# A change to a kernel

A Trainium2 kernel in raw Bass. Each change is traced through the code before it is run; then its result is given, and at the end why.

## The inputs

From the reference program:

~~~python
D_MODEL = 1024
BATCH = 1
SEQ = 1024
DEPTH = 1
CHUNK = 64
LEFT_CHUNKS = 8
BAND = (LEFT_CHUNKS + 1) * CHUNK
ATT_HEADS = 8
ATT_HEAD_DIM = 64
ATT_WIDTH = ATT_HEADS * ATT_HEAD_DIM
MAX_REL_DIST = 128
SGU_CHUNK = 128
SGU_GROUPS = 4
SGU_WIDTH = 512
SGU_GROUP_DIM = SGU_WIDTH // SGU_GROUPS
N_BRANCHES = 2
IN_WIDTH = 3 * ATT_WIDTH + 2 * SGU_WIDTH + N_BRANCHES * D_MODEL
D_FF = -(-(8 * D_MODEL) // (3 * 256)) * 256
EPS = 1e-6
_first_inputs = first_inputs
_narrow_inputs = first_inputs
D_PLE = 256
M_HEADS = 4
M_HEAD_DIM = 128
M_WIDTH = M_HEADS * M_HEAD_DIM
M_CONV = 5
M_CHUNK = 64
N_GATE = 4 * M_HEADS
A_HEADS = 8
A_KV_HEADS = 2
A_HEAD_DIM = 64
A_WIDTH = A_HEADS * A_HEAD_DIM
A_KV_WIDTH = A_KV_HEADS * A_HEAD_DIM
A_GROUP = A_HEADS // A_KV_HEADS
WINDOW = 128
A_BLOCK = 128
MIX_WIDTH = M_WIDTH + A_WIDTH
IN_WIDTH_2 = 4 * M_WIDTH + N_GATE + A_WIDTH + 2 * A_KV_WIDTH
D_FF_2 = ((-(-8 * D_MODEL // 3) + 255) // 256) * 256
ALPHA = (2 * DEPTH) ** 0.25
KW = 16
def setup_inputs(seed=0):
    out = dict(first_inputs(seed))
    for name, value in second_inputs(seed + 1).items():
        if name != "x":
            out[name + "_2"] = value
    for name, value in third_inputs(seed + 2).items():
        if name != "x":
            out[name + "_3"] = value
    return out
def setup_inputs(seed=0):
    import zlib
    import numpy as np
    out = dict(_drawn_inputs(seed))
    spreads = {}
    factors = {'conv_b_2': 35.832}
    for name, (base, spread) in spreads.items():
        noise = np.random.default_rng([zlib.crc32(name.encode()), seed]).standard_normal(out[name].shape)
        drawn = base * np.exp(spread * noise) if base else spread * noise
        out[name] = __import__('jax').numpy.asarray(drawn.astype(out[name].dtype))
    for name, factor in factors.items():
        out[name] = (out[name] * factor).astype(out[name].dtype)
    return out
~~~

## The kernel

This version passes the check below. Parts that the changes do not touch are left out, as marked.

~~~python
from contextlib import ExitStack, contextmanager
import numpy as np
import concourse.bass as bass
from concourse import mybir
F32 = mybir.dt.float32
F32R = mybir.dt.float32r
ALU = mybir.AluOpType
ACT = mybir.ActivationFunctionType
P = 128
TOK = 1024
HALF = 512
D = 1024
KT = D // P
TT = TOK // P
# ... lines 15 to 19 left out
        self.q_t, self.k_t, self.v_tok, self.v_t, self.scores = q_t, k_t, v_tok, v_t, scores
        self.probs, self.probs_t, self.total, self.bias = probs, probs_t, total, bias
class Turns:
# ... lines 23 to 28 left out
    def next(self, name):
        self.base[name] = self.base.get(name, 0) + 1
        return self.count(name)
# ... lines 32 to 39 left out
    def loop(self, times, **per):
        first, turn, block = dict(self.base), self.turn, self.block
        with self.engine.Fori(0, times) as i:
            self.reg, self.per = i, per
            yield i
        self.reg, self.per = None, {}
        for name in {*self.base, *first}:
            grown = self.base.get(name, 0) - first.get(name, 0)
            assert grown == per.get(name, 0), (name, grown, per.get(name, 0))
            self.base[name] = first.get(name, 0) + grown * times
        assert (self.turn - turn) % 2 == 0 and (self.block - block) % 2 == 0
class Chain:
    def __init__(self, engine, sem):
        self.engine, self.sem, self.n, self.waited = engine, sem, 0, 0
# ... lines 54 to 66 left out
PARAMS = [("norm_mix", 8), ("b_gate", 16), ("norm_ffn", 8), ("norm_final", 8),
          ("heads", 52), ("gate_b", 1), ("sink", 8),
# ... lines 69 to 78 left out
TAPS = 5
# ... lines 80 to 86 left out
STEP_HALVES = 2 * PRODUCTS + 4
BEGUN = 3
FREE_BEHIND_PAIR = (-1, 0, 1, 1, 2, 3, 4)
# ... lines 90 to 96 stand in the diff
PLAIN_1 = BEHIND_0 - MIXED_0
PLAIN_2 = PLAIN_1 + BEHIND_1 - MIXED_1
PLAIN_3 = PLAIN_2 + BEHIND_2 - MIXED_2
HALVES_0 = PRODUCTS * EARLY_PAIRS
SUMS_0 = 4 * EARLY_PAIRS
HALVES_1 = HALVES_0 + STEP_HALVES * STEPS + 4
HALVES_2 = HALVES_1 + STEP_HALVES * STEPS
# ... lines 104 to 111 stand in the diff
CONV_TAPS = 31
REACH = CONV_TAPS // 2
GLU_PAR = CONV_TAPS + 3
# ... lines 115 to 119 left out
def keys_1(p):
# ... lines 121 to 129 left out
def mixer_program(nc, x_t, blocks, n_blocks, params, consts, bias_1, bias_2, bias_3, sgu_rows, sgu_w, p_t,
                  out_t):
    with ExitStack() as ctx:
        def at(name, kib, shape, dtype=F32):
            return nc.alloc_sbuf_tensor_at(name, shape, dtype, offset=RESERVED + int(kib * 1024))
        ctx.enter_context(nc.sbuf_tensor("arena", [P, 52 * 1024 - 256], F32))
# ... lines 136 to 147 left out
        rstd = at("rstd", 188, [P, TOK])
        normed = at("normed", 192, [P, 2, TOK])
        out_rows = at("out_rows", 24, [P, KT, TOK])
        def attention_buffers(base, kib, probs_kib, bias_kib, bias_width):
            return Buffers(
                q_t=at(base + "q_t", kib, [P, TOK]), k_t=at(base + "k_t", kib + 4, [P, TOK]),
                v_tok=at(base + "v_tok", kib + 8, [P, TT, P]), v_t=at(base + "v_t", kib + 12, [P, TOK]),
# ... lines 155 to 157 left out
                bias=at(base + "bias", bias_kib, [P, 2, bias_width]))
        band = attention_buffers("band_", 88, 152, 190, ATT_BIAS_1)
# ... lines 160 to 172 left out
        act_g = at("act_g", 120, [P, TOK])
        hid = at("hid", 124, [P, TOK])
        first_root = at("first_root", 196, [P, TOK])
# ... lines 176 to 184 left out
        two_stages = at("two_stages", 128, [P, 2, 2, TOK])
        x22_stage = at("x22_stage", 176, [P, QUARTER, HALF])
        last_sum = at("last_sum", 186, [P, HALF])
# ... lines 188 to 193 stand in the diff
        last_part_hi = at("last_part_hi", 80, [P, TOK], F32R)
        last_part_lo = at("last_part_lo", 84, [P, TOK], F32R)
        gate_rows = at("gate_rows", 120, [P, TOK])
# ... lines 197 to 213 left out
        before = at("before", 193.75, [64, TT])
# ... lines 215 to 228 left out
        local.q_t = at("local_queries", 124, [P, TOK])
        local.k_t = conv_in[:, 1, 4:TOK + 4]
# ... lines 231 to 238 left out
        near = Buffers(
            q_t=at("near_q_t", 140.625, [P, TOK]), k_t=at("near_k_t", 144.625, [P, TOK]),
            v_tok=at("near_v_tok", 148.625, [P, TT, P]), v_t=at("near_v_t", 156.625, [P, TOK]),
            scores=at("near_scores", 164.625, [P, 2, 2, 384]), probs=at("near_probs", 152.625, [P, 2, 2, 384]),
            probs_t=at("near_probs_t", 158.625, [P, 2, 2, 3, P]), total=at("near_att_sum", 172.625, [P, TOK]),
            bias=at("near_bias", 188.625, [P, 2, N_BIAS_3]))
# ... lines 245 to 248 left out
        q_bias = at("q_bias", 203.6875, [P, HEAD_PAIRS])
# ... lines 250 to 257 left out
        y_conv = at("y_conv", 24, [P, CONV_TILES, TOK])
        y_root = at("y_root", 40, [P, CONV_TILES, TOK])
        g_hi = at("g_hi", 56, [P, CONV_TILES, TOK], F32R)
# ... lines 261 to 266 stand in the diff
        acc_all = ctx.enter_context(nc.psum_tensor("acc", [P, 4 * TOK], F32))
        acc = [acc_all[:, s * TOK:(s + 1) * TOK] for s in range(2)]
        turned = [acc_all[:, 2 * TOK + b * HALF:2 * TOK + (b + 1) * HALF] for b in range(3)]
        att_out = acc_all[:, 2 * TOK + 3 * HALF:4 * TOK]
        def sem(name):
            return ctx.enter_context(nc.semaphore(name))
# ... lines 273 to 277 left out
        const_in, x_back, bias_in, sgu_in = sem("const_in"), sem("x_back"), sem("bias_in"), sem("sgu_in")
        mask_in, p_in, group_in, stored = sem("mask_in"), sem("p_in"), sem("group_in"), sem("stored")
        rows_ready, hi_ready, lo_ready = sem("rows_ready"), sem("hi_ready"), sem("lo_ready")
# ... lines 281 to 284 left out
        exp_done, p_ready, first_scored = sem("exp_done"), sem("p_ready"), sem("first_scored")
        turned_full, turned_copied, pv_done = sem("turned_full"), sem("turned_copied"), sem("pv_done")
# ... lines 287 to 300 left out
        row_hi, prod_full, snapped, joined = sem("row_hi"), sem("prod_full"), sem("snapped"), sem("joined")
        gate_scaled, x_staged, first_in = sem("gate_scaled"), sem("x_staged"), sem("first_in")
        ple_out, ple_loaded, gate_taken, gate_used = sem("ple_out"), [sem("ple_loaded_0"), sem("ple_loaded_1")], sem("gate_taken"), sem("gate_used")
# ... lines 304 to 309 stand in the diff
        def col(name, k=0):
            return par[:, COL[name] + k:COL[name] + k + 1]
        block = ctx.enter_context(nc.Block())
# ... lines 313 to 324 left out
        def pass_acc(t, turns=1):
            for _ in range(turns):
                t.next(f"acc{t.turn % 2}")
                t.turn += 1
        def await_all_taken(e, t):
            for s in range(2):
                e.wait_ge(acc_free[s], t.count(f"acc{s}"))
        def take_block(pe, t):
            pe.wait_ge(w_split, t.next("block"))
            t.block += 1
            return (t.block - 1) % 2
# ... lines 336 to 338 left out
        def product(pe, t, pieces, fresh, parts_from=None, begun=None):
            s = claim(pe, t)
            last = len(pieces) - 1
            for n, (slot, tile, hi, lo) in enumerate(pieces):
                if parts_from is not None:
                    pe.wait_ge(lo_ready, parts_from + n + 1)
                for m, (w, part) in enumerate(((w_hi, hi), (w_hi, lo), (w_lo, hi))):
                    for half in range(2):
# ... lines 347 to 351 left out
                        elif begun is not None and n == 0 and m == 0 and half == 0:
# ... lines 353 to 356 left out
        def feature_block(pe, t, parts_from=None, begun=None):
            slot = take_block(pe, t)
            product(pe, t, [(slot, k, x_hi[:, k, :], x_lo[:, k, :]) for k in range(KT)], begun is None, parts_from, begun)
# ... lines 360 to 402 left out
        def turn_tiles(pe, t, source):
            s = claim(pe, t)
            for i in range(TT):
                ins = pe.transpose(acc[s][:, i * P:(i + 1) * P], source[:, i * P:(i + 1) * P], ident[:, :])
            ins.then_inc(acc_full[s], 1)
            take_turn(pe, t)
# ... lines 409 to 428 left out
        def split_hi(act, t, source, hi):
            act.activation(hi, source, ACT.Copy).then_inc(hi_ready, 1)
            t.next("hi_ready")
        def split_lo(dve, t, source, hi, lo, offset=None):
            dve.wait_ge(hi_ready, t.next("hi_ready"))
# ... lines 434 to 493 left out
        def norm_tensor(pe, t, idle, centre=False, held=False, beside=None, release=False):
# ... lines 495 to 518 left out
        def inverse_root(act, ch, out, source, eps, scale=1.0):
# ... lines 520 to 522 left out
        def squares(act, t, k, source, offset=0.0):
            if k >= 2:
                act.wait_ge(square_used, t.next("square_used"))
            act.activation(square[:, k % 2, :], source, ACT.Square, bias=offset).then_inc(squared, 1)
# ... lines 527 to 534 left out
        def norm_scalar(act, t, ch, mode, centre=False, rows=False, eps="eps6", beta=None,
# ... lines 536 to 552 left out
            elif not summed:
                if not rows and t.some("acc0"):
                    await_all_taken(act, t)
                    act.wait_ge(hi_ready, t.count("hi_ready"))
# ... lines 557 to 567 left out
            inverse_root(act, ch, rstd[:, :], acc[s], eps).then_inc(acc_free[s], 1)
            if beside is not None:
                beside(2)
            for k in range(KT):
# ... lines 572 to 576 left out
                if mode == "hold":
                    squares(act, t, k, row, col(beta, k))
                    if k % 2 == 0:
                        act.activation(h[:, k, :], row, ACT.Identity, bias=col(beta, k)).then_inc(hi_ready, 1)
# ... lines 581 to 584 left out
                if mode == "keep" and beta is not None:
                    for out, made in ((h[:, k, :], kept), (x_hi[:, k, :], hi_ready)):
                        act.activation(out, row, ACT.Identity, scale=ALPHA, bias=small[:, 16 + k:17 + k]).then_inc(made, 1)
# ... lines 588 to 592 left out
                else:
                    act.activation(x_hi[:, k, :], row, ACT.Identity, bias=col(beta, k)).then_inc(hi_ready, 1)
# ... lines 595 to 629 left out
        def norm_vector(dve, t, ch, mode, gain, centre=False, rows=False, summed=False, beta=None, beside=None):
# ... lines 631 to 645 left out
            for k in range(KT + 1):
                if k < KT:
                    if k >= 2 and k % 2 == 0 and mode == "hold":
                        dve.wait_ge(hi_ready, t.next("hi_ready"))
# ... lines 650 to 675 left out
            if mode == "hold":
                dve.wait_ge(hi_ready, t.next("hi_ready"))
# ... lines 678 to 689 left out
        def att_tensor(pe, t, a, keys, next_block=True, joint=False, sink=0, beside=None, idle=(0, 0)):
# ... lines 691 to 694 left out
            def score(p):
                first, count, _ = keys(p)
# ... lines 697 to 716 left out
            def turn_probs(p):
# ... lines 718 to 722 left out
                for side in range(2):
                    pe.wait_ge(p_ready, t.next("p_ready"))
                    for _ in range(0 if p == 0 or values_first else 2 if side and keys(p - 1)[1] > HALF else 1):
                        pe.wait_ge(turned_copied, t.next("turned_copied"))
                    for c in range(min(4, -(-count // P))):
                        ins = turn(side, side, c, c)
                    ins.then_inc(turned_full, 1)
                if count > HALF:
                    for side in range(2):
                        ins = turn(2, side, 4, side)
                    ins.then_inc(turned_full, 1)
            def weigh_values(p):
                first, count, _ = keys(p)
                tiles = -(-count // P)
                if p == TT - 1 or values_first:
                    for _ in range(3 if count > HALF else 2):
                        pe.wait_ge(turned_copied, t.next("turned_copied"))
# ... lines 740 to 745 left out
                if p % 4 == 3:
                    ins.then_inc(pv_done, 1)
# ... lines 748 to 770 left out
        def joint_vector(dve, t, ch, a, keys, limits, sink):
            def take_scores(p):
                _, count, bias_at = keys(p)
# ... lines 774 to 782 left out
            def norm_probs(p):
                count, own = keys(p)[1], 8 * (p % 2)
                for _ in range(2):
                    dve.wait_ge(exp_done, t.next("exp_done"))
                ch.link(dve.reciprocal(small[:, own + 4:own + 6], small[:, own + 2:own + 4]))
                ch.sync()
                for side in range(2):
                    probs = a.probs[:, p % 2, side, sink:sink + count]
                    dve.tensor_scalar(probs, probs, small[:, own + 4 + side:own + 5 + side], None, ALU.mult)\
                       .then_inc(p_ready, 1)
# ... lines 793 to 797 left out
        def att_vector(dve, t, ch, a, keys):
            def take_scores(p):
                _, count, bias_at = keys(p)
                slots = [await_acc(dve, t) for _ in range(2)]
                ch.link(dve.memset(small[:, 60:61], 3e38))
                ch.sync()
                for side, s in enumerate(slots):
                    dve.tensor_tensor_reduce(
                        out=a.scores[:, side, 0:count], in0=acc[s][:, 0:count],
                        in1=a.bias[:, side, bias_at:bias_at + count], scale=-1.0,
                        scalar=small[:, 60:61], op0=ALU.add, op1=ALU.min,
                        accum_out=small[:, side:side + 1]).then_inc(acc_free[s], 1)
            def norm_probs(p):
                count = keys(p)[1]
                for side in range(2):
                    dve.wait_ge(exp_done, t.next("exp_done"))
# ... lines 814 to 816 left out
                    dve.tensor_scalar(probs, probs, small[:, 4 + side:5 + side], None, ALU.mult).then_inc(p_ready, 1)
            for p in range(TT + 1):
                if p >= 1:
                    norm_probs(p - 1)
                if p < TT:
# ... lines 822 to 828 stand in the diff
                    own = 8 * (p % 2)
                    if side == 0:
                        act.wait_ge(first_scored, t.next("first_scored"))
# ... lines 832 to 835 left out
                    act.activation(a.probs[:, p % 2, side, 0:sink + count], a.scores[:, p % 2, side, 0:sink + count],
                                   ACT.Exp, scale=-1.0, bias=small[:, own + side:own + side + 1],
                                   accum_out=small[:, own + 2 + side:own + 3 + side]).then_inc(exp_done, 1)
# ... lines 839 to 843 left out
                act.activation(probs, a.scores[:, side, 0:count], ACT.Exp,
                               scale=-1.0, bias=small[:, side:side + 1],
                               accum_out=small[:, 2 + side:3 + side]).then_inc(exp_done, 1)
            def copy_turned(p):
                count = keys(p)[1]
                for side in range(2):
                    full = min(4, count // P)
                    act.wait_ge(turned_full, t.next("turned_full"))
                    act.activation(a.probs_t[:, p % 2, side, 0:full, :],
                                   turned[side][:, 0:full * P].rearrange("p (c q) -> p c q", q=P), ACT.Copy)\
                        .then_inc(turned_copied, 1)
                if count > HALF:
                    w = count - HALF
                    act.wait_ge(turned_full, t.next("turned_full"))
                    act.activation(a.probs_t[0:w, p % 2, :, 4, :],
                                   turned[2][0:w, 0:2 * P].rearrange("p (s q) -> p s q", q=P), ACT.Copy)\
                        .then_inc(turned_copied, 1)
            def take_outputs(half):
                act.wait_ge(pv_done, t.next("pv_done"))
                if half == 0 and t.some("lo_ready"):
                    act.wait_ge(lo_ready, t.count("lo_ready"))
                func, offset = (ACT.Copy, 0.0) if bias is None else (ACT.Identity, bias)
                if by_columns:
# ... lines 867 to 870 left out
                    out, source = a.total[:, half * HALF:(half + 1) * HALF], att_out
                ch.link(act.activation(out, source, func, bias=offset))
            for n in range(TT + 2):
# ... lines 874 to 879 stand in the diff
                    copy_turned(n - 1)
            ch.sync()
        def add_row(dve, t, j):
            s = await_acc(dve, t)
            dve.tensor_tensor(h[:, j, :], h[:, j, :], acc[s], ALU.add).then_inc(acc_free[s], 1)
# ... lines 885 to 903 stand in the diff
        def k_vector(dve, t, a):
            pass_acc(t)
            s = await_acc(dve, t)
            dve.tensor_tensor(a.k_t[:, :], acc[s], first_root[:, :], ALU.mult).then_inc(acc_free[s], 1)
        def att1_tensor(pe, t):
            keep_clock(pe, 12)
            for _ in range(KT):
# ... lines 911 to 923 stand in the diff
            pe.wait_ge(root_ready, 1)
            mixed_pair(pe, t, 0, 0, EARLY_PRODUCT_OF)
            with t.loop(EARLY_PAIRS - 1, half=PRODUCTS, snap=3, join=4):
                mixed_pair(pe, t, 0, None, EARLY_PRODUCT_OF)
        def early_gates_scalar(act, t):
            def plain(branch):
# ... lines 930 to 932 left out
                act.activation(plain_gate[:, branch, :], plain_gate[:, branch, :], ACT.Sigmoid,
                               bias=col("b_gate", 8 * branch + 1)).then_inc(plain_gated, 1)
                act.wait_ge(plain_gated, branch + 1)
# ... lines 936 to 946 stand in the diff
                act.dma_start(gates_dram[:, 2 * i + 3, :], low_gate[:, :]).then_inc(low_out, 16)
            def snaps_free(i):
                if i:
# ... lines 950 to 962 left out
            for i in range(EARLY_PAIRS):
                mixed_pair_scalar(act, t, 0, FREE_BEHIND_PAIR, "pair" if i < EARLY_PAIRS - 1 else None, lambda: high(i),
                                  (lambda: low(i - 1)) if i else (lambda: plain(1)), snaps_free=lambda: snaps_free(i))
            low(EARLY_PAIRS - 1)
            act.wait_ge(prod_full, HALVES_0)
            act.activation(first_root[:, :], rstd[:, :], ACT.Copy).then_inc(root_kept, 1)
            act.wait_ge(root_kept, 1)
        def early_gates_out(act):
            act.wait_ge(high_out, 16 * EARLY_PAIRS)
            act.wait_ge(low_out, 16 * EARLY_PAIRS)
            for branch in range(2):
                act.wait_ge(plain_out[branch], 16)
        def early_gates_vector(dve, t):
            def plain(branch):
                s = await_acc(dve, t)
                dve.tensor_tensor(plain_gate[:, branch, :], acc[s], rstd[:, :], ALU.mult).then_inc(acc_free[s], 1)
# ... lines 979 to 992 left out
            for i in range(EARLY_PAIRS):
                if i:
# ... lines 995 to 1001 stand in the diff
                if i:
                    dve.wait_ge(low_out, 16 * i)
                dve.wait_ge(joined, t.count("join"))
                dve.tensor_tensor(low_gate[:, :], snaps[:, :], rstd[:, :], ALU.mult).then_inc(low_scaled, 1)
# ... lines 1006 to 1029 stand in the diff
            split_lo(dve, t, band.total[:, :], att_hi[:, where, :].rearrange("p a n -> p (a n)"),
                     att_lo[:, where, :].rearrange("p a n -> p (a n)"))
        def att1_vector(dve, t, ch):
# ... lines 1033 to 1042 stand in the diff
        def sgu_tensor(pe, t):
            for pair in range(2):
                if pair:
                    feature_block(pe, t)
                    feature_block(pe, t)
                for q in range(2):
                    pe.wait_ge(vs_gelu, t.next("vs_gelu"))
                    turn_tiles(pe, t, vs_t[:, q, :])
            with t.loop(2, acc0=1, acc1=1, block=2):
                feature_block(pe, t)
                feature_block(pe, t)
            pe.wait_ge(sgu_w_ready, 1)
            pe.wait_ge(ln_ready, TT)
            for g in range(SGU_TILES):
                if g == 2:
                    feature_block(pe, t)
# ... lines 1059 to 1065 left out
            feature_block(pe, t)
            await_parts(pe, t, SGU_TILES)
        def gate_biases(act, ch, n):
            for branch in range(2):
                ch.link(act.activation(small[:, 56 + branch:57 + branch],
                                       par[:, bass.ds(n + COL["b_gate"] + 8 * branch, 1)], ACT.Copy))
# ... lines 1072 to 1077 left out
        def sigmoid_of(act, branch):
            act.activation(gate[:, branch, :], gate[:, 1, :] if branch else GATE, ACT.Sigmoid,
                           bias=small[:, 56 + branch:57 + branch]).then_inc(gate_ready, 1)
        def make_gate(dve, t, branch):
            s = await_acc(dve, t)
            dve.tensor_tensor(gate[:, 1, :] if branch else GATE, acc[s], first_root[:, :], ALU.mult).then_inc(acc_free[s], 1)
        def sgu_scalar(act, t, ch):
# ... lines 1085 to 1097 left out
            act.activation(small[:, 24:32], small[:, 32:48].rearrange("p (n two) -> p n two", two=2)[:, :, 1],
                           ACT.Sqrt, bias=col("eps6")).then_inc(std_ready, 1)
# ... lines 1100 to 1121 left out
        def sgu_vector(dve, t, ch):
            def take_u(j):
                s = await_acc(dve, t)
                dve.tensor_tensor(u_t[:, j, :], acc[s], first_root[:, :], ALU.mult).then_inc(acc_free[s], 1)
            for pair in range(2):
                for q in range(2):
                    s = await_acc(dve, t)
                    dve.tensor_tensor(vs_t[:, q, :], acc[s], first_root[:, :], ALU.mult).then_inc(acc_free[s], 1)
# ... lines 1130 to 1252 left out
        def mixed_pair(pe, t, first, made, products=PRODUCT_OF):
            for j, (bank, hi, lo, begins) in enumerate(products):
# ... lines 1255 to 1261 left out
                at_ = (first + j) % 4
# ... lines 1263 to 1395 left out
        def silu_gate(act, t, alpha):
# ... lines 1397 to 1400 left out
            act.activation(act_g[:, :], act_g[:, :], ACT.Silu, scale=1.0 / ALPHA if alpha else 1.0).then_inc(gated, 1)
# ... lines 1402 to 1443 left out
        MIXED_STEP_SCALAR = dict(acc0=4, acc1=4, used=STEP_HALVES, raw=3, first=2, sum=8, prod=14, join=8, hid_made=2,
                                 hi_ready=2, lo_ready=2)
        def mixed_ffn_scalar(act, t, ch):
            def gate_of():
# ... lines 1448 to 1450 left out
                act.activation(act_g[:, :], act_g[:, :], ACT.Silu).then_inc(gated, 1)
# ... lines 1452 to 1482 left out
        def mixed_ffn_ple_scalar(act, t, ch):
# ... lines 1484 to 1486 left out
            def gate_of():
                s = await_acc(act, t)
                act.wait_ge(lo_ready, t.count("lo_ready"))
                act.activation(act_g[:, :], acc[s], ACT.Silu, scale=1.0 / ALPHA).then_inc(acc_free[s], 1)
# ... lines 1491 to 1515 left out
        def ple_pair_scalar(act, t, n):
            def gate():
                act.wait_ge(joined, t.ahead("join", 2))
                act.activation(act_g[:, :], act_g[:, :], ACT.Sigmoid, scale=1.0 / ALPHA).then_inc(gate_taken, 1)
            def low_gate():
# ... lines 1521 to 1548 left out
        def join_high(dve, t):
            dve.wait_ge(snapped, t.ahead("snap", 3))
            dve.tensor_tensor(act_g[:, HALF:TOK], high_sum[:, :], BANK_C, ALU.add).then_inc(joined, 1)
            dve.tensor_tensor(act_g[:, 0:HALF], high_sum[:, :], BANK_D, ALU.add).then_inc(joined, 1)
# ... lines 1553 to 1560 left out
        def join_pair(dve, t, ch, alpha, last=False):
            dve.wait_ge(lo_ready, t.count("lo_ready"))
            join_high(dve, t)
            if last:
                dve.wait_ge(joined, t.ahead("join", 2))
                dve.tensor_tensor(act_g[:, :], act_g[:, :], rstd[:, :], ALU.mult).then_inc(gate_scaled, 1)
# ... lines 1567 to 1585 left out
            else:
                dve.wait_ge(joined, t.ahead("join", 2))
                dve.tensor_tensor(act_g[:, :], act_g[:, :], rstd[:, :], ALU.mult).then_inc(gate_scaled, 1)
# ... lines 1589 to 1605 left out
        def mixed_step_vector(dve, t, ch, alpha, last=False):
# ... lines 1607 to 1616 left out
        def mixed_ffn_vector(dve, t, ch):
            def hidden(beside):
                s = await_acc(dve, t)
                dve.wait_ge(lo_ready, t.count("lo_ready"))
                dve.tensor_tensor(act_g[:, :], acc[s], rstd[:, :], ALU.mult).then_inc(acc_free[s], 1)
                s = await_acc(dve, t)
                dve.tensor_tensor(hid[:, :], acc[s], rstd[:, :], ALU.mult).then_inc(acc_free[s], 1)
# ... lines 1624 to 1626 left out
                dve.tensor_tensor(act_g[:, :], hid[:, :], act_g[:, :], ALU.mult).then_inc(hid_made, 1)
# ... lines 1628 to 1687 left out
        def ple_pair_vector(dve, t, ch, n):
# ... lines 1689 to 1708 left out
            dve.tensor_tensor(low, low, rstd[:, :] if n == 0 else snaps[:, :], ALU.mult).then_inc(gate_used, 1)
# ... lines 1710 to 1720 left out
            ch.link(ins) if n < HEAD_PAIRS - 1 else ins.then_inc(sum_ready, 1)
# ... lines 1722 to 1742 left out
        def raw_norm_scalar(act, t, ch, gain, root, rows, eps="eps6", ahead=None):
            for k in range(KT):
# ... lines 1745 to 1750 left out
                act.activation(x_hi[:, k, :], h[:, k, :], ACT.Identity, scale=col(gain, k)).then_inc(hi_ready, 1)
# ... lines 1752 to 1758 left out
            inverse_root(act, ch, root, RAW_MEAN, eps).then_inc(root_ready, 1)
        def hidden_scalar(act, t, rows, raw=False):
            for k in range(2):
                if raw:
# ... lines 1763 to 1765 left out
                    act.activation(act_g[:, :], act_g[:, :], ACT.Silu).then_inc(gated, 1)
                else:
# ... lines 1768 to 1770 left out
                    act.activation(act_g[:, :], acc[s], ACT.Silu).then_inc(acc_free[s], 1)
# ... lines 1772 to 1783 left out
        def ffn_scalar(act, t, ch, raw=False):
# ... lines 1785 to 1787 left out
        def raw_norm_vector(dve, t, ch, gain, rows, ahead=None):
            def lower(k):
                dve.wait_ge(hi_ready, t.next("hi_ready"))
# ... lines 1791 to 1818 left out
        def raw_hidden_vector(dve, t, ch, rows):
            for k in range(2):
                s = await_acc(dve, t)
                dve.tensor_tensor(act_g[:, :], acc[s], rstd[:, :], ALU.mult).then_inc(acc_free[s], 1)
# ... lines 1823 to 1826 left out
                dve.tensor_tensor(hid[:, :], acc[s], rstd[:, :], ALU.mult).then_inc(acc_free[s], 1)
                dve.wait_ge(acc_free[s], t.count(f"acc{s}"))
                dve.wait_ge(gated, t.next("gated"))
                dve.tensor_tensor(hid[:, :], hid[:, :], act_g[:, :], ALU.mult).then_inc(hid_made, 1)
                dve.wait_ge(hid_made, t.next("hid_made"))
                split_lo(dve, t, hid[:, :], hid_hi[:, k, :], hid_lo[:, k, :])
        def hidden_vector(dve, t, ch, rows):
            for k in range(2):
# ... lines 1835 to 1842 left out
                dve.tensor_tensor(hid[:, :], act_g[:, :], acc[s], ALU.mult).then_inc(acc_free[s], 1)
# ... lines 1844 to 1872 left out
        def gates_scalar(act, t, ch):
            act.dma_start(masks[:, :, :], consts[:, 2 * P:4 * P].rearrange("p (a b) -> p a b", b=P)).then_inc(mask_in, 16)
            s = await_acc(act, t)
            act.activation(gate_rows[:, :], acc[s], ACT.Identity, bias=col("gate_b")).then_inc(acc_free[s], 1)
# ... lines 1877 to 1879 left out
            act.activation(soft[:, :], soft[:, :], ACT.Ln, bias=1.0).then_inc(soft_ready, 1)
# ... lines 1881 to 2061 left out
        def head_scalar(act, t, ch, head):
            def conv_silu(head, part):
# ... lines 2064 to 2066 left out
                act.activation(conv_out[:, part, :], conv_out[:, part, :], ACT.Silu,
                               bias=head_par[:, TAPS + part * (TAPS + 1):TAPS + 1 + part * (TAPS + 1)])\
# ... lines 2069 to 2108 left out
            act.activation(stats[:, 36:44], stats[:, 20:36].rearrange("p (n two) -> p n two", two=2)[:, :, 1], ACT.Sqrt,
                           bias=col("eps6")).then_inc(soft_ready, 1)
# ... lines 2111 to 2240 left out
        def window_tensor(pe, t):
# ... lines 2242 to 2244 left out
            for n in range(HEAD_PAIRS):
# ... lines 2246 to 2248 left out
                else:
                    await_all_taken(pe, t)
# ... lines 2251 to 2264 left out
        def window_scalar(act, t, ch):
# ... lines 2266 to 2268 left out
            for n in range(HEAD_PAIRS):
                act.dma_start(local.bias[:, :, 0:3 * P], bias_2[n]).then_inc(bias_in, 16)
                s = await_acc(act, t)
                act.activation(local.q_t[:, :], acc[s], ACT.Copy, scale=0.125).then_inc(acc_free[s], 1)
# ... lines 2273 to 2283 left out
        def window_vector(dve, t, ch):
            pass_acc(t, 2)
            add_rows(dve, t, ch)
            ch.link(dve.tensor_scalar(small[:, 40:48], par[:, COL["sink"]:COL["sink"] + 8], -1.0, None, ALU.mult))
            ch.sync()
            for n in range(HEAD_PAIRS):
# ... lines 2290 to 2296 left out
                dve.wait_ge(bias_in, t.next("bias_in") * 16)
# ... lines 2298 to 2450 left out
        def near_scalar(act, t, ch):
            def take(dst, func, scale=1.0, bias=0.0):
                s = await_acc(act, t)
                act.activation(dst, acc[s], func, scale=scale, bias=bias).then_inc(acc_free[s], 1)
            def take_by_columns(dst, func, scale=1.0, bias=0.0):
                s = await_acc(act, t)
                act.activation(dst.rearrange("p (c r) -> p c r", r=GRID_ROWS), columns(acc[s]), func, scale=scale,
                               bias=bias).then_inc(acc_free[s], 1)
            def load_bias(pair):
                act.dma_start(near.bias[:, :, :], bias_3[pair]).then_inc(bias_in, 16)
# ... lines 2461 to 2489 left out
        def conv_scalar(act, t, ch):
            def take_z(j):
                s = await_acc(act, t)
                act.activation(z_conv[j], acc[s], ACT.Silu, bias=col("b_z", j)).then_inc(acc_free[s], 1)
            def take_y(g):
                s = await_acc(act, t)
                act.activation(y_conv[:, g, :], acc[s], ACT.Identity, bias=col("pw_b", g)).then_inc(acc_free[s], 1)
                act.wait_ge(acc_free[s], t.count(f"acc{s}"))
                act.activation(y_root[:, g, :], y_conv[:, g, :], ACT.Square).then_inc(squared, 1)
            def take_log(use, bank, out, eps="eps6", scale=1.0):
                act.wait_ge(stat_full, use + 1)
                act.activation(out, STAT[bank], ACT.Ln, bias=col(eps), scale=scale).then_inc(stat_free, 1)
# ... lines 2502 to 2553 left out
        def near_vector(dve, t, ch):
            ch.link(dve.memset(small[:, 60:61], 3e38))
            conv_taps(dve, ch, (CONV_TILES - 1) * TAPS_BY_GLU, TAPS_EARLY)
            for n in range(HEAD_PAIRS):
# ... lines 2558 to 2570 left out
                dve.wait_ge(bias_in, t.next("bias_in") * 16)
# ... lines 2572 to 2617 left out
        def _(sp):
# ... lines 2619 to 2698 left out
        def _(pool):
# ... lines 2700 to 2715 left out
            def low_half(first, j, source, made):
                at_ = (first + j) % 4
# ... lines 2718 to 2739 left out
            def split_rows(p, n2_loaded, n1_loaded, made, used):
                for half in range(4):
                    slot, at_ = p if half < 2 else 1 - p, (2 * p + half) % 4
# ... lines 2743 to 2800 left out
        def _(pe):
# ... lines 2802 to 2820 left out
        def _(act):
# ... lines 2822 to 2851 left out
        def _(dve):
# ... lines 2853 to 2874 left out
def column_block(w, n):
    return w[:, n * P:(n + 1) * P].reshape(KT, P, P).transpose(1, 0, 2)
# ... lines 2877 to 2879 left out
def ffn_blocks(w_in, w_out, ahead=()):
    hidden = w_in.shape[1] // 2 // P
    for i in range(hidden // 2 + 1):
# ... lines 2883 to 2886 left out
        yield from [column_block(w_in, c) for c in columns[:1]] + rows + [column_block(w_in, c) for c in columns[1:]]
def mixed_ffn_blocks(w_in, w_out, ahead=()):
    hidden = w_in.shape[1] // 2 // P
    for k in range(2):
        yield column_block(w_in, k)
        yield column_block(w_in, hidden + k)
    for k in range(2, hidden):
        yield column_block(w_in, k)
        yield column_block(w_in, hidden + k)
        if k % 2 == 0:
            yield from row_blocks(w_out, k - 2, 2)
# ... lines 2898 to 2911 stand in the diff
    yield column_block(w_in, 20)
    yield column_block(w_in, 28)
    for n in range(KT + 1):
# ... lines 2915 to 2925 left out
def second_blocks(w_in, w_out, w_ffn_in, w_ffn_out, w_ple_gate, w_ple_proj):
    gates, a_q, a_k = 2048, 2064, 2576
    yield column_block(spread_gates(w_in[:, gates:a_q]), 0)
    yield column_block(w_in, 0)
    yield column_block(w_in, 4)
    for head in range(M_HEADS):
        yield column_block(w_in, 8 + head)
        if head:
            yield from row_blocks(w_out, head - 1)
        following = [column_block(w_in, head + 1), column_block(w_in, 4 + head + 1)] if head < M_HEADS - 1 \
            else [column_block(w_in[:, a_k:], 1), column_block(w_in[:, a_k:], 0)]
        out_gate = column_block(w_in, 12 + head)
        yield from (following[0], out_gate, following[1]) if head else (out_gate, *following)
    q_heads = w_in[:, a_q:a_k].reshape(D, 2, 4, 64)
    out_heads = w_out[512:].reshape(2, 4, 64, D)
    ple_blocks = row_blocks(w_ple_proj, 0, 2)
    for n in range(HEAD_PAIRS + 1):
        if n < HEAD_PAIRS:
            yield column_block(q_heads[:, :, n].reshape(D, P), 0)
        if n == 0:
            yield from row_blocks(w_out, M_HEADS - 1)
        if n == HEAD_PAIRS:
# ... lines 2948 to 2951 left out
    yield from mixed_ffn_blocks(w_ffn_in, w_ffn_out, [column_block(w_ple_gate, 1), column_block(w_ple_gate, 0)])
# ... lines 2953 to 2975 left out
        first, count, at = BIAS_3[p]
# ... lines 2977 to 3061 left out
~~~

## The check

Each version is built for the chip and then run in the instruction-level simulator with its race detector on. The run must end, and the outputs must be finite and agree with the reference within bounds. A version can fail by a data race, a semaphore race, a deadlock, NaN or inf, wrong values, a read of memory that it has not written, or a refusal by the build. The simulator fills memory that was never written with NaN and refuses most reads of bytes that still belong to an earlier tile. The race detector takes semaphore waits and drains, with what follows from them, as order. Queue order serves between TensorE's matmuls and transposes, except in the row-tile case below; on another engine it does not order a compute instruction's write after an earlier compute instruction's read, whatever the distance. It also counts as data races, when nothing orders them, two engines on one PSUM bank and 32-partition quadrant, reads included; two matmuls from different row tiles of one tiling mode into one bank and quadrant; and two Pool instructions in which different Q7 cores both read or both write the same 16 partitions, the cores being counted from each operand's start partition. A wait on an engine's compute instruction covers its earlier compute instructions. Most reads of SBUF or PSUM bytes last written under another tensor's name are refused, padding included.

## Change 1, to the kernel above

~~~diff
--- before.py
+++ after.py
@@ -90,7 +90,10 @@
 FREE_BEHIND_ROWS = (-2, -1, 0, 1, 2, 3, 4)
 FREE_FOR_ROWS = (-1, 0, 1, -2)
 EARLY_TILES = 7
-EARLY_PAIRS = EARLY_TILES - 1
+GATE_PAIRS = EARLY_TILES - 1
+HEADS = 8
+HEAD_PAIRS = HEADS // 2
+EARLY_PAIRS = GATE_PAIRS + HEAD_PAIRS - 1
 MIXED_0, BEHIND_0 = 4, 4 + 2 * EARLY_PAIRS
 MIXED_1, BEHIND_1 = 56, 56 + 6 * STEPS + 2
 MIXED_2, BEHIND_2 = 155, 155 + 6 * STEPS + 10
@@ -104,8 +107,6 @@
 FFN_SUMS = 2
 ALL_HALVES = HALVES_2 + STEP_HALVES + 2 * PRODUCTS
 ATT_BIAS_1 = 640
-HEADS = 8
-HEAD_PAIRS = HEADS // 2
 PLE_PARTS = 2 * KT
 SGU_TILES = 4
 CONV_TILES = 4
@@ -188,6 +189,7 @@
         ple_in = at("ple_in", 128, [P, 4, TOK])
         t3_hi = at("t3_hi", 104, [P, QUARTER, HALF], F32R)
         t3_lo = at("t3_lo", 112, [P, QUARTER, HALF], F32R)
+        band_qk = at("band_qk", 88, [P, 2, TOK])
         low_gate = at("low_gate", 128, [P, TOK])
         plain_gate = at("plain_gate", 132, [P, 2, TOK])
         gates_in = at("gates_in", 24, [P, 2 * EARLY_TILES, TOK])
@@ -261,6 +263,7 @@
         g_lo = at("g_lo", 72, [P, CONV_TILES, TOK], F32R)
         r_dram = nc.dram_tensor("r_dram", (64, TOK), F32).ap()
         q_dram = nc.dram_tensor("q_dram", (64, TOK), F32).ap()
+        qk_dram = nc.dram_tensor("qk_dram", (P, 2 * (HEAD_PAIRS - 1), TOK), F32).ap()
         gates_dram = nc.dram_tensor("gates_dram", (P, 2 * EARLY_TILES, TOK), F32).ap()
         ple_dram = nc.dram_tensor("ple_dram", (P, KT, TOK), F32).ap()
         ends_dram = nc.dram_tensor("ends_dram", (64, 16), F32).ap()
@@ -304,6 +307,7 @@
         high_scaled, low_scaled, high_gated, low_gated = sem("high_scaled"), sem("low_scaled"), sem("high_gated"), sem("low_gated")
         plain_gated, root_kept, x_back_late = sem("plain_gated"), sem("root_kept"), sem("x_back_late")
         high_out, low_out, plain_out = sem("high_out"), sem("low_out"), [sem("plain_out_0"), sem("plain_out_1")]
+        qk_back = sem("qk_back")
         gates_back = [sem(f"gates_back_{i}") for i in range(3)]
         mix_made, mix_hi_made, mix_ready = sem("mix_made"), sem("mix_hi_made"), sem("mix_ready")
         v_chain, s_chain = sem("v_chain"), sem("s_chain")
@@ -822,7 +826,7 @@
                     take_scores(p)
         def columns(x):
             return x.rearrange("p (r c) -> p c r", r=GRID_ROWS)
-        def att_scalar(act, t, ch, a, keys, joint=False, sink=0, bias=None, by_columns=False):
+        def att_scalar(act, t, ch, a, keys, joint=False, sink=0, bias=None, by_columns=False, behind_scores=None):
             def exponential(p, side):
                 count = keys(p)[1]
                 if joint:
@@ -874,6 +878,8 @@
                 if n < TT:
                     for side in range(2):
                         exponential(n, side)
+                if n == TT - 1 and behind_scores is not None:
+                    behind_scores()
                 if n in (5, 9):
                     take_outputs(n // 9)
                 if 1 <= n <= TT:
@@ -885,19 +891,20 @@
         def add_rows(dve, t, ch):
             for j in range(KT):
                 add_row(dve, t, j)
-        def projections_tensor(pe, t):
-            turn_tiles(pe, t, band.v_t)
-            feature_block(pe, t)
+        def scores_may_begin(pe, t, unit):
+            if unit:
+                pe.wait_ge(qk_back, 16 * unit)
             pe.wait_ge(joined, 4 * EARLY_PAIRS)
             keep_clock(pe, 5)
             await_all_taken(pe, t)
-        def v_and_k_scalar(act, t, a):
+        def v_scalar(act, t, a):
             s = await_acc(act, t)
             act.activation(a.v_tok[:, :, :].rearrange("p a b -> p (a b)"), acc[s], ACT.Copy).then_inc(acc_free[s], 1)
-            pass_acc(t)
-        def v_and_q_vector(dve, t, a, root):
+        def v_vector(dve, t, a, root):
             s = await_acc(dve, t)
             dve.tensor_tensor(a.v_t[:, :], acc[s], root[:, :], ALU.mult).then_inc(acc_free[s], 1)
+        def v_and_q_vector(dve, t, a, root):
+            v_vector(dve, t, a, root)
             s = await_acc(dve, t)
             dve.scalar_tensor_tensor(out=a.q_t[:, :], in0=acc[s], scalar=0.125, in1=root[:, :], op0=ALU.mult,
                                      op1=ALU.mult).then_inc(acc_free[s], 1)
@@ -911,13 +918,18 @@
                 t.next("squared")
             feature_pair(pe, t, expect_parts(t, KT), lambda: raw_mean(pe, t), KT - 2)
             early_gates_tensor(pe, t)
-            with t.loop(2, acc0=20, acc1=20, block=6, p_ready=32, turned_copied=40, hi_ready=2, lo_ready=2):
-                for _ in range(2):
-                    projections_tensor(pe, t)
-                    att_tensor(pe, t, band, keys_1, idle=(4, 1))
+            turn_tiles(pe, t, band.v_t)
+            feature_block(pe, t)
+            for unit in range(HEAD_PAIRS):
+                scores_may_begin(pe, t, unit)
+                att_tensor(pe, t, band, keys_1, idle=(4, 1))
+                if unit < HEAD_PAIRS - 1:
+                    await_all_taken(pe, t)
+                    turn_tiles(pe, t, band.v_t)
+                else:
                     feature_block(pe, t)
-                    t.next("hi_ready")
-                    t.next("lo_ready")
+                t.next("hi_ready")
+                t.next("lo_ready")
         def early_gates_tensor(pe, t):
             feature_block(pe, t)
             feature_block(pe, t, begun=BEGUN)
@@ -936,11 +948,17 @@
                 act.dma_start(gates_dram[:, branch, :], plain_gate[:, branch, :]).then_inc(plain_out[branch], 16)
             def high(i):
                 act.wait_ge(high_scaled, i + 1)
+                if i >= GATE_PAIRS:
+                    act.dma_start(qk_dram[:, 2 * (i - GATE_PAIRS), :], act_g[:, :]).then_inc(high_out, 16)
+                    return
                 act.activation(act_g[:, :], act_g[:, :], ACT.Sigmoid, bias=col("b_gate", i + 2)).then_inc(high_gated, 1)
                 act.wait_ge(high_gated, i + 1)
                 act.dma_start(gates_dram[:, 2 * i + 2, :], act_g[:, :]).then_inc(high_out, 16)
             def low(i):
                 act.wait_ge(low_scaled, i + 1)
+                if i >= GATE_PAIRS:
+                    act.dma_start(qk_dram[:, 2 * (i - GATE_PAIRS) + 1, :], low_gate[:, :]).then_inc(low_out, 16)
+                    return
                 act.activation(low_gate[:, :], low_gate[:, :], ACT.Sigmoid, bias=col("b_gate", 8 + i + 2))\
                    .then_inc(low_gated, 1)
                 act.wait_ge(low_gated, i + 1)
@@ -995,7 +1013,8 @@
                     dve.wait_ge(high_out, 16 * i)
                 join_high(dve, t)
                 dve.wait_ge(joined, t.ahead("join", 2))
-                dve.tensor_tensor(act_g[:, :], act_g[:, :], rstd[:, :], ALU.mult).then_inc(high_scaled, 1)
+                dve.scalar_tensor_tensor(out=act_g[:, :], in0=act_g[:, :], scalar=1.0 if i < GATE_PAIRS else 0.125,
+                                         in1=rstd[:, :], op0=ALU.mult, op1=ALU.mult).then_inc(high_scaled, 1)
                 join_low(dve, t, 0)
                 join_low(dve, t, 1)
                 pair_joined(t)
@@ -1006,24 +1025,30 @@
             dve.wait_ge(low_scaled, EARLY_PAIRS)
             dve.wait_ge(root_kept, 1)
             dve.wait_ge(plain_out[1], 16)
-        def att1_unit_scalar(act, t, ch, unit):
+        def load_band_bias(act, unit):
             act.dma_start(band.bias[:, :, :], bias_1[bass.ds(unit, 1)].rearrange("a p s k -> p (a s) k")).then_inc(bias_in, 16)
-            v_and_k_scalar(act, t, band)
-            att_scalar(act, t, ch, band, keys_1)
+        def att1_unit_scalar(act, t, ch, unit, behind_scores=None):
+            att_scalar(act, t, ch, band, keys_1, behind_scores=behind_scores)
             split_hi(act, t, band.total[:, :], att_hi[:, bass.ds(unit, 1), :].rearrange("p a n -> p (a n)"))
             t.next("lo_ready")
         def att1_scalar(act, t, ch):
             early_gates_scalar(act, t)
+            load_band_bias(act, 0)
+            v_scalar(act, t, band)
+            pass_acc(t)
             early_gates_out(act)
             ch.reset()
-            with t.loop(HEAD_PAIRS - 1, acc0=10, acc1=10, turned_full=20, pv_done=2, hi_ready=1, lo_ready=1) as i:
-                att1_unit_scalar(act, t, ch, i)
-                pass_acc(t, 2)
+            def load_next(i):
+                load_band_bias(act, i + 1)
+                act.dma_start(band_qk[:, :, :], qk_dram[:, bass.ds(2 * i, 2), :]).then_inc(qk_back, 16)
+            with t.loop(HEAD_PAIRS - 1, acc0=9, acc1=9, turned_full=20, pv_done=2, hi_ready=1, lo_ready=1) as i:
+                att1_unit_scalar(act, t, ch, i, lambda: load_next(i))
+                pass_acc(t)
+                v_scalar(act, t, band)
                 ch.reset()
             att1_unit_scalar(act, t, ch, HEAD_PAIRS - 1)
             ch.reset()
         def att1_unit_vector(dve, t, ch, unit):
-            k_vector(dve, t, band)
             dve.wait_ge(bias_in, t.next("bias_in") * 16)
             att_vector(dve, t, ch, band, keys_1)
             where = bass.ds(unit, 1)
@@ -1033,10 +1058,12 @@
             dve.wait_ge(x_staged, 4)
             v_and_q_vector(dve, t, band, rstd)
             early_gates_vector(dve, t)
+            k_vector(dve, t, band)
             ch.reset()
-            with t.loop(HEAD_PAIRS - 1, acc0=10, acc1=10, exp_done=16, bias_in=1, hi_ready=1, lo_ready=1) as i:
+            with t.loop(HEAD_PAIRS - 1, acc0=9, acc1=9, exp_done=16, bias_in=1, hi_ready=1, lo_ready=1) as i:
                 att1_unit_vector(dve, t, ch, i)
-                v_and_q_vector(dve, t, band, first_root)
+                v_vector(dve, t, band, first_root)
+                pass_acc(t)
                 ch.reset()
             att1_unit_vector(dve, t, ch, HEAD_PAIRS - 1)
             ch.reset()
@@ -2898,14 +2925,17 @@
     yield from ahead
     yield from row_blocks(w_out, hidden - 2, 2)
 def first_blocks(w_in, w_br_att, w_br_sgu, w_out, w_ffn_in, w_ffn_out):
-    for hp in range(HEAD_PAIRS):
+    yield column_block(w_in, 8)
+    yield column_block(w_in, 0)
+    for n in range(1, KT):
+        yield column_block(w_in, 20 + n)
+        yield column_block(w_in, 28 + n)
+    for hp in range(1, HEAD_PAIRS):
+        yield column_block(w_in, hp)
+        yield column_block(w_in, 4 + hp)
+    yield column_block(w_in, 4)
+    for hp in range(1, HEAD_PAIRS):
         yield column_block(w_in, 8 + hp)
-        yield column_block(w_in, hp)
-        if hp == 0:
-            for n in range(1, KT):
-                yield column_block(w_in, 20 + n)
-                yield column_block(w_in, 28 + n)
-        yield column_block(w_in, 4 + hp)
     for group in (4, 3):
         for j in range(4):
             yield column_block(w_in, 4 * group + j)
~~~

### Trace

1. The diff, hunk by hunk.
- Constants: `GATE_PAIRS` = 6, `HEAD_PAIRS` = 4, `EARLY_PAIRS` goes from 6 to 9. `BEHIND_0` goes from 16 to 22, `SUMS_0` from 24 to 36, and `HALVES_0` grows.
- New SBUF name `band_qk` at 88 KiB, shape [P, 2, TOK].
- New DRAM tensor `qk_dram`, shape (P, 6, TOK).
- New semaphore `qk_back`.
- `att_scalar` gains `behind_scores`, called at n = 7 after `exponential(7, side)`.
- `projections_tensor` becomes `scores_may_begin`, which waits on `qk_back`. `v_scalar` loses its `pass_acc`, and `v_vector` is split out.
- `att1_tensor`: the loop is unrolled over four units, and the turn and K block move ahead of it.
- `high(i)` and `low(i)`: for i ≥ 6 they send DMAs to `qk_dram` from `act_g` and `low_gate`, with no sigmoid.
- Vector early pair: `scalar_tensor_tensor` with scalar 1.0 or 0.125.
- `att1_scalar`: the bias load moves, `load_next` writes `band.bias` and `band_qk`, and the loop counts become acc 9/9.
- `att1_vector`: `k_vector` runs once, and the loop has `v_vector` plus `pass_acc`.
- `first_blocks`: new weight order.

2. Weight order. New order: 8 (V0), 0 (Q0), seven gate pairs, (1,5), (2,6), (3,7), 4, then 9, 10, 11. That is 2 + 14 + 6 + 1 + 3 = 26 blocks, against 4·3 + 14 = 26 before.
On TensorE, `feature_pair` and the two plain gate blocks come before the mixed blocks (`MIXED_0` = 4). Nine mixed pairs take blocks 4 to 21, which matches `BEHIND_0` = 22. K0 follows in `feature_block(pe, t)`.
V1 to V3 must be taken by `att_tensor` with `next_block=True`; those lines are left out. Pair 6 gives high = column 1 (Q1, scaled 0.125) and low = column 5 (K1). They go to `qk_dram` rows 0 and 1, which matches the q, k order in `band_qk`.

3. Accumulator turns.
Old loop: 40 turns per two units, so 20 per unit. These are the turn, the K block, `att_tensor` and the trailing block, which leaves `att_tensor` 17 turns (16 scores and one block).
New unit 0 to 2: 17 + 1 (`turn_tiles`) = 18, which equals acc0=9, acc1=9.
ScalarE per trip: 16 in `att_scalar`, one `pass_acc` for the V block, and one in `v_scalar`, total 18.
VectorE per trip: 16, `v_vector`, `pass_acc`, total 18.
Before the loop all three engines count a turn, then K: `v_scalar` with `pass_acc`, and `k_vector` with its own pass. Unit 3 has 17 + 1, as before. The counts agree, so no hang arises here.

4. Semaphore counts of the early pairs. `high_out` and `low_out` each get 16 per pair for i = 0 to 8, and `early_gates_out` waits for 144 on each.
`high_gated` is waited only for i < 6, with values 1 to 6.
VectorE rewrites `act_g` after `dve.wait_ge(high_out, 16 * i)` and `low_gate` after `dve.wait_ge(low_out, 16 * i)`. So each DMA is complete before its source is rewritten, and one DMA is in flight per semaphore.
The `qk_dram` reads in `load_next` come after `early_gates_out(act)`, which closes that read after write. The index `bass.ds(2 * i, 2)` gives rows 0-1, 2-3 and 4-5, all inside 6.

5. `qk_back`. It is incremented by 16 in trips 0, 1 and 2, and TensorE waits for 16, 32 and 48 at units 1, 2 and 3. The second DMA is issued only after exponentials of unit 1, which need scores that follow the wait for 16. A count therefore cannot be filled by a later DMA.
`bias_in` works the same way: load i+1 comes after unit i's scores, which VectorE takes only after `bias_in` ≥ 16(i+1).

6. Write after read by `load_next`. Can the DMAs overwrite `band.bias`, q or k while they are still read?
They are issued after `exponential(7, 1)`, which must follow VectorE's `take_scores(7)`. That instruction is the last reader of `a.bias`, and it waits on `await_acc` for TensorE's last score matmul, the last reader of q and k.
The wait itself lies in lines 839 to 843, which are left out. The turn count of step 3 points to `await_acc` or an `acc_free` wait there. No printed line shows a race.

7. Moved `v_scalar` and `turn_tiles`. The turn reads `band.v_t` after `await_all_taken(pe, t)`, which covers `v_vector`'s increment of `acc_free`.
`v_scalar` writes `v_tok` after `await_acc` on that turn. The turn is a TensorE instruction after the unit's `weigh_values`, and a wait on it covers the earlier ones.
The first turn follows the early pairs, and `v_t` is written before `early_gates_vector`. A wait that orders it lies in `claim`, whose lines are left out.

8. The new name `band_qk`. It spans 88 KiB to 96 KiB, since 2 × 1024 × 4 B = 8192 B per partition.
`band = attention_buffers("band_", 88, ...)` places `band_q_t` at 88 to 92 KiB and `band_k_t` at `kib + 4`, 92 to 96 KiB. These are the same bytes under different tensor names, each made by its own `alloc_sbuf_tensor_at`.
Unit 0: q is written by `v_and_q_vector` as `a.q_t[:, :]` and k by `k_vector` as `a.k_t[:, :]`. The readers use `band`, so the names match.
Unit 1: who writes q and k under `band_q_t` and `band_k_t`? `v_and_q_vector` is replaced by `v_vector` in the loop, and `k_vector` has left `att1_unit_vector`. The only writer is `act.dma_start(band_qk[:, :, :], qk_dram[...])`.
The reader is `att_tensor(pe, t, band, keys_1, idle=(4, 1))`, still given `band`. No hunk rebinds `band.q_t` or `band.k_t` to views of `band_qk`, and `score` is not changed. Its body is left out, but the buffers reach it only through `a`.
After `pe.wait_ge(qk_back, 16)`, `score(0)` of unit 1 reads bytes at 88 KiB as `band_q_t` that were last written as `band_qk`. The wait guarantees that the DMA has landed, so this happens on every schedule. The check refuses most reads of bytes last written under another tensor's name.

9. Remaining places. `scalar_tensor_tensor` takes two SBUF inputs, `act_g` and `rstd`, both from partition 0, which is the quadrant condition given in the Trainium skill, "VectorE: DVE Perf Modes". The DMAs are float32 to float32, with no cast.
`band_qk` adds no space, because it overlays the arena. `pe.wait_ge(joined, 4 * EARLY_PAIRS)` is 36, four joins for each of nine pairs. The other programs that use `EARLY_PAIRS` and `SUMS_0` are left out.

10. Weighing. The counts, turns and DMA orderings close on the printed lines. A fault could be met earlier in left-out lines, such as the mixed-pair lines or the wait behind step 6, and none is shown.
The name mismatch of step 8 is certain on every schedule and is met at the first score matmul of unit 1. The forecast is a refused read of bytes held under another tensor's name.

Verdict before the run: it reads memory that it has not written, or goes out of bounds (chance of passing: 7 in 100).

### Result

The version read memory that it had not written, or went out of bounds.

~~~text
RuntimeError: Attempt to read data for sbuf tensor band_q_t_64 (id: 22) accessed memory that's potentially conflicting with
  - band_qk_110 (line 135, 
~~~

## Trying a fix

Step 8 found this: the reader `band_q_t_64` (id 22) is `band.q_t`, and the conflicting holder `band_qk_110` is `load_next`'s destination. The message is cut after "line 135,". `band.k_t` has the same slip. Both attributes must name the tensor that the DMA writes.

~~~diff
--- before.py
+++ after.py
@@ -191,4 +191,5 @@
         t3_lo = at("t3_lo", 112, [P, QUARTER, HALF], F32R)
         band_qk = at("band_qk", 88, [P, 2, TOK])
+        band.q_t, band.k_t = band_qk[:, 0, :], band_qk[:, 1, :]
         low_gate = at("low_gate", 128, [P, TOK])
         plain_gate = at("plain_gate", 132, [P, 2, TOK])
~~~

Unit 0's vector writes, the later DMAs and every score matmul now use one tensor name for 88 to 96 KiB, in the order q, k. `local.k_t` is already a sliced view, so the form should build. No count or space total changes. The remaining risks are a left-out line that kept the old `band.q_t` before the rebinding, and a race in the later units that the refusal hid. A pass is more likely than not. Chance of passing: 77 in 100.

The patched version passed the check.

The run confirms that the read is accepted and that no second fault showed in the simulator; the patched version was not run on a chip. The rebinding only quiets the check: addresses, transfers and waits stay the same. It adds no order and gives up no part of the change. The attributes and the DMA have to agree on the tensor, so DMAs into the old `band.q_t` and `band.k_t`, with the wait raised to match, would be another place to mend.

## Why change 1 failed

The rule is the check's own: most reads of SBUF or PSUM bytes last written under another tensor's name are refused, however well the write and the read are ordered. Before the change, `v_and_q_vector` and `k_vector` wrote q and k in each unit under the names that `att_tensor` reads. By the offsets and the wait in the code, only the checker objects: the right q and k reach the right addresses in order (chip not run).

The trace in hindsight. The forecast was right, and step 8 decided it. Steps 2, 3, 6, 7 and 9 rested on left-out lines: the V blocks inside `att_tensor`, its 17 turns, the wait ahead of `exponential(7, 1)`, the order of the first turn, and the other users of `EARLY_PAIRS`. The patched version differs only in the tensor that `band.q_t` and `band.k_t` name, and it passed, so those doubts are settled for the simulator.

To carry over. When a change adds a new SBUF name over bytes that existing tensors already own, for instance to merge two loads into one DMA, check that every later reader reads under the name that last wrote those bytes.
